# A change to a kernel

A Trainium2 kernel in raw Bass. Each change is traced through the code before it is run; then its result is given, and at the end why.

## The inputs

From the reference program:

~~~python
D_MODEL = 1024
BATCH = 1
SEQ = 512
DEPTH = 2
N_MIXERS = 2
N_A_LAYERS = (DEPTH + 1) // 2
N_B_LAYERS = DEPTH // 2
DIL_CONFIGS = ((128, 1), (512, 4), (2048, 16))
N_GROUPS = len(DIL_CONFIGS)
A_HEADS = 8
A_HEAD_DIM = 128
A_WIDTH = A_HEADS * A_HEAD_DIM
A_QKV_COLS = 3 * N_GROUPS * A_WIDTH
B_HEADS = 8
Q_LORA = 256
KV_LORA = 128
NOPE_DIM = 128
ROPE_DIM = 64
V_DIM = 128
QK_DIM = NOPE_DIM + ROPE_DIM
B_IN_COLS = Q_LORA + KV_LORA + ROPE_DIM
D_FF = 4 * D_MODEL
ROPE_THETA = 10000.0
EPS = 1e-6
Q_BLOCK = 128
NEG_FILL = -1e30
DEPTH_2 = 1
D_MIX = D_MODEL
D_ATTN = D_MIX // 2
D_LRU = D_MIX - D_ATTN
HEAD_DIM = 64
V_DIM_2 = 2 * HEAD_DIM
N_ATTN_HEADS = D_ATTN // V_DIM_2
N_LRU_BLOCKS = 8
LRU_BLOCK = D_LRU // N_LRU_BLOCKS
CONV_WIDTH = 4
CONV_PAD = (CONV_WIDTH // 2, CONV_WIDTH - 1 - CONV_WIDTH // 2)
LRU_C = 8.0
MIX_IN = 3 * D_ATTN + 2 * D_LRU
D_FF_2 = ((8 * D_MODEL // 3 + 127) // 128) * 128
N_SUB = 3
_first_inputs = second_inputs
def setup_inputs(seed=0):
    out = dict(first_inputs(seed))
    for name, value in second_inputs(seed + 1).items():
        if name != "x":
            out[name + "_2"] = value
    return out
def setup_inputs(seed=0):
    import zlib
    import numpy as np
    out = dict(_drawn_inputs(seed))
    spreads = {}
    factors = {'norm_mix': 3.663,
     'a_q_gain': 8.0,
     'a_k_gain': 8.0,
     'b_q_a_gain': 8.0,
     'b_kv_a_gain': 4.324,
     'b_q_gain': 8.0,
     'b_k_gain': 8.0,
     'b_ada_2': 4.08,
     'norm_g_2': 4.033,
     'lru_lambda_2': 25.167,
     'conv_w_2': 5.209,
     'conv_b_2': 8.0,
     'lru_w_gate_2': 5.924,
     'lru_b_gate_2': 8.0}
    for name, (base, spread) in spreads.items():
        noise = np.random.default_rng([zlib.crc32(name.encode()), seed]).standard_normal(out[name].shape)
        drawn = base * np.exp(spread * noise) if base else spread * noise
        out[name] = __import__('jax').numpy.asarray(drawn.astype(out[name].dtype))
    for name, factor in factors.items():
        out[name] = (out[name] * factor).astype(out[name].dtype)
    return out
~~~

## The kernel

This version passes the check below. Parts that the changes do not touch are left out, as marked.

~~~python
from contextlib import ExitStack
import numpy as np
import concourse.bass as bass
from concourse import mybir
F32 = mybir.dt.float32
F32R = mybir.dt.float32r
I32 = mybir.dt.int32
ALU = mybir.AluOpType
ACT = mybir.ActivationFunctionType
AX = mybir.AxisListType
P = 128
T = 512
RES = 4
D = 1024
KT = D // P
UNIT = KT * P
# ... lines 17 to 22 left out
FFN_CHUNKS = 4
HID = 22
HALF = HID // 2
# ... lines 26 to 28 left out
ROW = 4 * T
A_UNITS = HEADS * 9
U_A = 0
U_AO = U_A + A_UNITS
U_F0 = U_AO + KT
U_BIN = U_F0 + FFN_CHUNKS * 16
U_BQ = U_BIN + 4
U_BK = U_BQ + 3
U_BV = U_BK + 1
U_BO = U_BV + 1
U_F1 = U_BO + KT
U_S1 = U_F1 + FFN_CHUNKS * 16
U_MI = U_S1 + 2 * 3 * HALF
# ... lines 42 to 48 stand in the diff
def slot(u):
    if u < R2:
        return u % 3
    if u < R3:
        return (u - R2) % 4
    return ((R3 - R2) % 4 + (u - R3) % 3) % 4
def slot_use(u):
    return sum(slot(v) == slot(u) for v in range(u))
COLS = {}
def _cols():
    n = 0
    for name, width in (("norm_mix", 16), ("norm_ffn", 16), ("a_q_gain", 3), ("a_k_gain", 3),
                        ("b_q_a_gain", 2), ("b_kv_a_gain", 1), ("b_q_gain", 2), ("b_k_gain", 2),
# ... lines 62 to 68 left out
def build(nc, stream, x_in, cols_in, crow_in, lam_in, pos_in, ada_in, gate_in, rope_in, consts_in, mask_in, out, stop="all"):
    with ExitStack() as ctx:
# ... lines 71 to 88 left out
        raw = fixed("raw", [P, 4, UNIT])
        w_hi = fixed("w_hi", [P, 4, UNIT], F32R)
        w_lo = fixed("w_lo", [P, 4, UNIT], F32R)
# ... lines 92 to 143 left out
        s_hi = at("s_hi", [P, HALF, T], arena + 16 * KB, F32R)
        s_lo = at("s_lo", [P, HALF, T], arena + 38 * KB, F32R)
# ... lines 146 to 172 left out
        S = {}
        names = ("gz mm lo hi raw0 raw1 raw2 raw3 x_in0 x_in1 par_in tab_in msk_in pre_a pre_v pre_p btab gw_in cpos_in out_st "
# ... lines 175 to 185 left out
        CREDIT = {"mm": 3, "lo": 3, "A_mx": 2, "A_T": 2, "A_PV": 1, "A_pt": 2, "A_oL": 1,
                  "AD": 3, "ADc": 1, "F_x": 4, "F_s": 2, "F_lo": 2, "B_oL": 1}
        def after(name, idx):
            v = idx + 1 + CREDIT.get(name, 0)
            return S[name], (max(v, 0) if isinstance(v, int) else v)
# ... lines 191 to 196 left out
        def f32(t):
            return t.bitcast(F32)
        def tile_of(t, sl, w):
            return t[:, sl, w * P:(w + 1) * P]
        block = ctx.enter_context(nc.Block())
        def b_out(e):
            def ends_unit(f):
                return (f < 12 and f % 4 == 3) or f in (19, 27)
            if ends_unit(e):
                return after("mm", U_BQ + e // 4 if e < 12 else U_BK if e == 19 else U_BV)
            return after("B_out", sum(not ends_unit(f) for f in range(e)))
        def sum_event(nn, last=True):
            return sum(8 if n in (0, 5, 6) else 2 for n in range(nn + last)) - last
# ... lines 210 to 221 left out
        def sw_out(ph, half, o):
            if o == KT - 1:
                return after("mm", (U_S1, U_S2)[ph] + 33 * half + 32)
            return after("Sw_out", (2 * ph + half) * (KT - 1) + o)
        @block.sync
        def _(sp):
            def load_unit(u, sl, use0):
                sp.wait_ge(*after("lo", u - 3))
                sp.dma_start(raw[:, sl, :], stream[bass.ds(u, 1)].rearrange("a p n -> (a p) n")) \
                  .then_inc(S[f"raw{sl}"], 16)
            def load_ada(c, sl):
                sp.wait_ge(*after("AD", c - 3))
                sp.dma_start(ada_raw[:, sl, :], ada_in[bass.ds(c, 1)].rearrange("a p n -> (a p) n")) \
                  .then_inc(S[f"ada{sl}"], 16)
# ... lines 236 to 240 left out
            for u in range(3):
                load_unit(u, slot(u), 0)
# ... lines 243 to 247 left out
            with sp.Fori(1, A_UNITS // 3) as i:
                for j in range(3):
                    load_unit(i * 3 + j, j, 0)
            for u in range(U_AO, U_F0):
                load_unit(u, slot(u), 0)
            def ffn_loads(layer):
                sp.wait_ge(*after(("A_oL", "B_oL")[layer], HEADS - 1))
                sp.dma_start(crow[:], crow_in).then_inc(S["crow_in"], 16)
                with sp.Fori(0, FFN_CHUNKS) as i:
                    for j in range(16):
                        load_unit((U_F0, U_F1)[layer] + i * 16 + j, slot((U_F0, U_F1)[layer] + j), 0)
# ... lines 259 to 261 left out
            for u in range(U_BIN, U_F1):
                load_unit(u, slot(u), 0)
                if u == U_BIN + 3:
                    sp.wait_ge(*after("F_x", 31))
                    sp.dma_start(b_cos[:], rope_in[2]).then_inc(S["btab"], 16)
                    sp.dma_start(b_sin[:], rope_in[3]).then_inc(S["btab"], 16)
            ffn_loads(1)
            loop = (UNITS - U_S1) // 3
            with sp.Fori(0, loop) as i:
                for j in range(3):
                    load_unit(U_S1 + i * 3 + j, slot(U_S1 + j), 0)
            for u in range(U_S1 + 3 * loop, UNITS):
                load_unit(u, slot(u), 0)
            for k in range(KT):
                sp.wait_ge(*y_added(2, k))
                sp.dma_start(out[:, k, :], x[:, k, :]).then_inc(S["out_st"], 16)
            sp.wait_ge(S["out_st"], 16 * KT)
# ... lines 279 to 297 stand in the diff
                    half = slice(64 * par, 64 * par + 64)
                    pool.wait_ge(*after("P_sq", 4 * i + 2 * par))
# ... lines 300 to 320 stand in the diff
                    pool.wait_ge(*after("M_ge", t - 2))
                nc.gpsimd.tensor_tensor(z, m_gl[:, t, :], m_gl[:, t, :], ALU.mult).then_inc(S["M_gl"], 1)
                pool.wait_ge(*after("M_gl", 3 * t))
# ... lines 324 to 331 stand in the diff
                pool.wait_ge(*after("M_hs", 2 * t))
                pool.wait_ge(*after("M_ge", t))
                nc.gpsimd.tensor_tensor(m_gl[:, t, :].rearrange("p (r i) -> p r i", r=RES),
                                        m_gl[:, t, :].rearrange("p (r i) -> p r i", r=RES),
                                        m_h[:, t, :].rearrange("p (i r) -> p r i", r=RES), ALU.mult).then_inc(S["M_hs"], 1)
                pool.wait_ge(*after("M_hs", 2 * t + 1))
                nc.gpsimd.tensor_scalar(m_gl[:, t, :], m_gl[:, t, :], 0.5, None, ALU.mult).then_inc(S["M_rec"], 1)
            for t in range(4):
# ... lines 340 to 348 stand in the diff
            credits(pe, "mm", "A_T", "A_PV")
            def mm3(o, whi, wlo, xh, xl, start, stop):
                nc.tensor.matmul(o, whi, xh, start=start, stop=False)
                nc.tensor.matmul(o, whi, xl, start=False, stop=False)
                return nc.tensor.matmul(o, wlo, xh, start=False, stop=stop)
            def unit(u, sl, o, xh, xl, ready=None):
                pe.wait_ge(*after("lo", u))
                for k in range(KT):
                    if ready:
                        pe.wait_ge(*ready(k))
                    last = mm3(o, tile_of(w_hi, sl, k), tile_of(w_lo, sl, k), xh[:, k, :], xl[:, k, :], k == 0, k == KT - 1)
                last.then_inc(S["mm"], 1)
            def unit_pair(u, slots, outs, xh, xl, ready):
                pe.wait_ge(*after("lo", u + 1))
                for k in range(KT):
                    pe.wait_ge(*ready(k))
                    for sl, o in zip(slots, outs):
                        last = mm3(o, tile_of(w_hi, sl, k), tile_of(w_lo, sl, k), xh[:, k, :], xl[:, k, :], k == 0, k == KT - 1)
                        if k == KT - 1:
                            last.then_inc(S["mm"], 1)
# ... lines 369 to 381 left out
            def transposes(src, o, n):
                for b in range(n):
                    last = nc.tensor.transpose(o[:, b * P:(b + 1) * P], src[:, b * P:(b + 1) * P], ident[:])
                return last
            def a_post(h, j, par):
# ... lines 387 to 392 left out
                if j < 6:
                    pe.wait_ge(*after("A_sl", 6 * h + j))
                    c = slice((j % 2) * T, (j % 2 + 1) * T)
                    nc.tensor.matmul(bank(7), ones_r[:], w_hi[:, 3, c], start=True, stop=False)
                    nc.tensor.matmul(bank(7), ones_r[:], w_lo[:, 3, c], start=False, stop=True).then_inc(S["A_ms"], 1)
# ... lines 398 to 417 left out
            def a_values(g, r):
# ... lines 419 to 423 left out
                for b in (1, 2):
                    last = nc.tensor.matmul(bank(6, P, r * P), a_v[:, b, r * P:(r + 1) * P], a_pt[:, r, (b + 1) * P:(b + 2) * P],
                                            start=(r == 0 and b == 1), stop=(r == 3 and b == 2), skip_group_check=True)
                if r == 3:
                    out = bank(6).rearrange("p (r i) -> p r i", r=RES)
                    for t in range(4):
                        for c in range(2):
                            u = (t + c) % 4
                            last = nc.tensor.matmul(out[:, :, 32 * t:32 * t + 32], a_v[:, 0, u * P:(u + 1) * P],
                                                    a_pt[:, :, c * P + 32 * t:c * P + 32 * t + 32],
                                                    start=False, stop=(c == 1), skip_group_check=True)
                last.then_inc(S["A_PV"], 1)
            def a_head(h, par, project=True, attend=True):
                for j in range(9):
                    n = 9 * h + j
                    if project:
                        first = not attend
                        if first and j == 0:
                            unit_pair(U_A, (0, 1), (bank(0), bank(1)), h_hi, h_lo, norm_ready(0))
                        elif not first or j >= 2:
# ... lines 444 to 456 left out
            def outward(u0, xh, xl, ready, free, kind, nn):
                pe.wait_ge(*free(1))
                unit_pair(u0, (slot(u0), slot(u0 + 1)), (bank(0), bank(1)), xh, xl, ready)
                for o in range(2, KT):
                    pe.wait_ge(*free(o))
                    unit(u0 + o, slot(u0 + o), bank(o % 4), xh, xl)
                if kind == "Y":
                    collected_sums(kind, nn)
            def ffn(layer, i, first=False, last=False):
                u0 = (U_F0, U_F1)[layer]
                c = 4 * layer + i
                for j in range(16):
                    if first and j in (0, 2):
# ... lines 470 to 476 left out
                    sl = slot(u0 + j)
                    if j == 1:
                        unit_pair(u0 + 16 * i, (slot(u0), sl), (bank(0), bank(1)), *FFN_IN[layer], norm_ready(1 + 2 * layer))
                        if first:
                            collected_sums("N", 1 + 2 * layer)
                    elif 2 <= j < 8:
                        unit(u0 + 16 * i + j, sl, bank(j % 4), *FFN_IN[layer])
                    elif j >= 8:
                        unit(u0 + 16 * i + j, sl, bank(j % 4), f_hi, f_lo,
                             (lambda k: after("F_lo", 8 * c + k)) if j == 8 else None)
                if last and layer == 1:
                    collected_sums("N", 4)
            def swiglu(ph, half):
                u0 = (U_S1, U_S2)[ph] + 33 * half
                c = 2 * ph + half
                for n in range(30):
# ... lines 493 to 495 left out
                    elif e >= 0:
                        pe.wait_ge(*after("Sw_s", HALF * c + e // 2))
# ... lines 498 to 500 left out
                    if n < 2:
                        if n == 1:
                            unit_pair(u0, (slot(u0), slot(u0 + 1)), (bank(0), bank(1)), h_hi, h_lo, norm_ready((4, 6)[ph]))
                        continue
                    if n < 22:
                        unit(u0 + n, slot(u0 + n), o, h_hi, h_lo)
                        continue
                    d = n - 22
                    for k in range(HALF):
                        w = HALF * d + k
                        u = u0 + 22 + w // KT
                        if w % KT == 0:
                            pe.wait_ge(*after("lo", u))
                        if d == 0:
                            pe.wait_ge(*after("Sw_lo", HALF * c + k))
                        m = mm3(o, tile_of(w_hi, slot(u), w % KT), tile_of(w_lo, slot(u), w % KT),
                                s_hi[:, k, :], s_lo[:, k, :], k == 0, k == HALF - 1)
# ... lines 518 to 532 left out
            with pe.Fori(0, 3) as i:
# ... lines 534 to 537 left out
            outward(U_AO, a_oh, a_ol, lambda k: after("A_oL", k), lambda o: after("R_x", o - 4), "N", 1)
            ffn(0, 0, first=True)
            with pe.Fori(1, FFN_CHUNKS - 1) as i:
                ffn(0, i)
            ffn(0, FFN_CHUNKS - 1, last=True)
# ... lines 543 to 548 left out
            unit_pair(U_BIN, (slot(U_BIN), slot(U_BIN + 1)), (bank(0), bank(1)), h_hi, h_lo, norm_ready(2))
            collected_sums("N", 2)
            b_sum(0)
            for o in range(2, 4):
                pe.wait_ge(*after("F_x", 28 + o))
                unit(U_BIN + o, slot(U_BIN + o), bank(o), h_hi, h_lo)
# ... lines 555 to 559 left out
            for e in range(28):
                if e < 12:
                    tiles = [(U_BQ + (2 * e + k) // KT, (2 * e + k) % KT, k) for k in range(2)]
                elif e < 20:
                    tiles = [(U_BK, e - 12, 2)]
                u = tiles[0][0] if e < 20 else U_BV
# ... lines 566 to 569 left out
                pe.wait_ge(*after("lo", u))
# ... lines 571 to 575 left out
                if e < 20:
                    for n, (u, w, k) in enumerate(tiles):
                        m = mm3(o, tile_of(w_hi, slot(u), w), tile_of(w_lo, slot(u), w), b_lh[:, k, :], b_ll[:, k, :],
                                n == 0, n == len(tiles) - 1)
                else:
                    half, tok = divmod(e - 20, 4)
                    c = slice(tok * P, (tok + 1) * P)
                    whi, wlo = (w[:, slot(U_BV), half * 512:(half + 1) * 512] for w in (w_hi, w_lo))
# ... lines 584 to 596 left out
            def b_step(h, par, r, scores=True, turn=True, values=True):
# ... lines 598 to 611 left out
                if values:
# ... lines 613 to 618 left out
                    for b in range(RES):
                        last = nc.tensor.matmul(bank(4 + vp, P, rr * P), b_hv[:, vp, b * P:(b + 1) * P],
                                                b_pt[:, (r - 3) % 2, b * P:(b + 1) * P], start=(b == 0), stop=(b == 3))
                    last.then_inc(S["B_PV"], 1)
            def b_head(h, par, first=False, prepare=True):
                for r in range(4):
                    b_step(h, par, r, turn=not (first and r < 2), values=not (first and r < 3))
# ... lines 626 to 632 left out
            b_head(0, 0, first=True)
            with pe.Fori(0, 3) as i:
# ... lines 635 to 640 left out
            outward(U_BO, h_hi, h_lo, lambda k: after("B_oL", k), lambda o: after("R_x", 8 + o - 4), "N", 3)
            ffn(1, 0, first=True)
            with pe.Fori(1, FFN_CHUNKS - 1) as i:
                ffn(1, i)
            ffn(1, FFN_CHUNKS - 1, last=True)
# ... lines 646 to 670 left out
            for n in range(20):
                if n == 0:
                    unit_pair(U_MI, (slot(U_MI), slot(U_MI + 1)), (bank(0), bank(1)), h_hi, h_lo, norm_ready(5))
                if n >= 2:
                    pe.wait_ge(*after("M_ev", n - 2))
                    unit(U_MI + n, slot(U_MI + n), bank(n % 2), h_hi, h_lo)
# ... lines 677 to 682 left out
            def c_step(m, scores=True, turn=True, values=True):
                if scores:
                    hd, r = divmod(m, 4)
# ... lines 686 to 688 left out
                    for s in range(2):
                        half = slice(64 * s, 64 * s + 64)
                        last = nc.tensor.matmul(bank(2 * (m % 2) + s), m_qk[half, hd, r * P:(r + 1) * P], m_qk[half, 4 + hd, :],
                                                start=True, stop=True)
                    last.then_inc(S["C_S"], 1)
# ... lines 694 to 698 left out
                if values:
                    hd, r = divmod(m - 3, 4)
# ... lines 701 to 705 left out
                    for b in range(RES):
                        last = nc.tensor.matmul(bank(6, P, r * P), m_v[:, hd, b * P:(b + 1) * P],
                                                m_wt[:, (m - 3) % 2, b * P:(b + 1) * P], start=(b == 0), stop=(b == 3))
                    last.then_inc(S["C_PV"], 1)
# ... lines 710 to 721 left out
            outward(U_MO, h_hi, h_lo, mixed, lambda o: after("MO_y", o - 4), "Y", 1)
# ... lines 723 to 726 left out
        def _(act):
            A = nc.scalar.activation
            def split(u, u0=None, more=0):
                u0 = u if u0 is None else u0
                if u0 >= UNITS:
                    return
                act.wait_ge(S[f"raw{slot(u0)}"], 16 * (slot_use(u0) + more + 1))
                act.wait_ge(*after("mm", u - 3))
                A(w_hi[:, slot(u0), :], raw[:, slot(u0), :], ACT.Copy).then_inc(S["hi"], 1)
            def squares(nn, k, src, ready):
                act.wait_ge(*ready)
# ... lines 738 to 740 left out
            def collected_squares(kind, nn, k, src, ready):
                act.wait_ge(*ready)
# ... lines 743 to 749 left out
            def y_squares(yy, k, ready):
                collected_squares("Y", yy, k, y[:, k, :], ready)
# ... lines 752 to 770 left out
            def a_head(h, par, project=True, attend=True, h0=0):
                more = (h - h0) * 3
                for j in range(9):
                    n = 9 * h + j
                    if project:
# ... lines 776 to 789 left out
                        if j < 6:
# ... lines 791 to 795 left out
                            A(w_hi[:, 3, (j % 2) * T:(j % 2 + 1) * T], sq[:, j % 2, :], ACT.Copy).then_inc(S["A_sh"], 1)
# ... lines 797 to 815 left out
            def outward(u0, rx, nn):
                for o in range(KT):
                    split(u0 + o + 2)
# ... lines 819 to 826 left out
            def ffn(layer, i, first=False, last=False):
                u0 = (U_F0, U_F1)[layer]
                c = 4 * layer + i
                for j in range(16):
                    u = u0 + 16 * i + j
                    if first and j == 2:
# ... lines 833 to 835 left out
                    if last:
                        split(u + 2)
                    else:
                        split(u + 2, u0 + j + 2, 4 * i)
# ... lines 840 to 843 left out
                    if 1 <= j < 9:
                        act.wait_ge(*after("F_s", 8 * c + j - 1))
                        if j == 1:
                            act.wait_ge(*after("mm", u0 + 16 * i - 1))
                        A(f_hi[:, j - 1, :], f_s[:, (j - 1) % 2, :], ACT.Copy).then_inc(S["F_hi"], 1)
                    if last and j >= 9:
# ... lines 850 to 852 left out
                if last:
# ... lines 854 to 856 left out
            def swiglu(ph, half):
                u0 = (U_S1, U_S2)[ph] + 33 * half
                c = 2 * ph + half
                act.preload_act_table_set("silu_and_others")
                for j in range(33):
                    split(u0 + j + 2)
                    if j < 22 and j % 2 == 0:
                        q = HALF * c + j // 2
                        act.wait_ge(*after("mm", u0 + j))
                        act.wait_ge(*after("Sw_s", q - 2))
                        A(s_g[:, q % 2, :], bank(j % 6), ACT.Silu).then_inc(S["Sw_g"], 1)
                    if 2 <= j <= 22 and j % 2 == 0:
                        q = HALF * c + j // 2 - 1
                        act.wait_ge(*after("Sw_s", q))
                        if j == 2 and c > 0:
                            act.wait_ge(*after("mm", u0 - 1))
# ... lines 873 to 877 left out
                    for d in range(KT - 1):
                        if half == 1 and 22 + (HALF * d + HALF - 1) // KT == j - 1:
# ... lines 880 to 908 left out
            with act.Fori(0, 3) as i:
# ... lines 910 to 913 left out
            outward(U_AO, ("R_x", 0), 1)
            condition(0)
            ffn(0, 0, first=True)
            with act.Fori(1, FFN_CHUNKS - 1) as i:
                ffn(0, i)
            ffn(0, FFN_CHUNKS - 1, last=True)
            def b_evac(e):
# ... lines 921 to 926 left out
                else:
                    half, tok = divmod(e - 20, 4)
                    dst = b_v[:, tok, half * 512:(half + 1) * 512]
                return dst
            def b_lat_square(o):
                split(U_BIN + o + 2)
# ... lines 933 to 953 left out
            for e in range(0, 28, 2):
                if e in (0, 4, 8, 12, 20):
                    split({0: U_BK - 1, 4: U_BK, 8: U_BV, 12: U_BO, 20: U_BO + 1}[e])
# ... lines 957 to 990 left out
            def b_head(h, par, first=False, prepare=True):
                for r in range(4):
                    if r == 0 and prepare:
                        b_squares(h + 1)
                    b_step(h, par, r, turn=not (first and r < 2))
                    if r == 1 and prepare:
                        b_roots(h + 1)
                    if r == 3 and not first:
# ... lines 999 to 1001 left out
            b_head(0, 0, first=True)
            with act.Fori(0, 3) as i:
# ... lines 1004 to 1009 left out
            outward(U_BO, ("R_x", 8), 3)
            condition(1)
            ffn(1, 0, first=True)
            with act.Fori(1, FFN_CHUNKS - 1) as i:
                ffn(1, i)
            ffn(1, FFN_CHUNKS - 1, last=True)
# ... lines 1016 to 1029 left out
            def m_evac(n):
                u = U_MI + n
# ... lines 1032 to 1113 left out
            act.wait_ge(*after("mm", U_MO - 1))
# ... lines 1115 to 1130 left out
            for o in range(KT):
                split(U_MO + o + 2)
# ... lines 1133 to 1136 left out
            norm(6, U_MO + 7, lambda k: ada_col(2, 0, k))
# ... lines 1138 to 1141 left out
        def _(dve):
            V = nc.vector
            credits(dve, "A_mx", "A_oL", "AD", "ADc", "F_x", "F_s", "F_lo", "B_oL")
            def norm(nn, gain, shift=None, src=None):
                def low(k):
                    dve.wait_ge(*after("N_hi", 8 * nn + k))
                    if shift is None:
                        V.tensor_tensor(h_lo[:, k, :], nrm[:, k % 2, :], f32(h_hi[:, k, :]), ALU.subtract).then_inc(S["N_lo"], 1)
                    else:
                        V.scalar_tensor_tensor(out=h_lo[:, k, :], in0=nrm[:, k % 2, :], scalar=shift(k), in1=f32(h_hi[:, k, :]),
                                               op0=ALU.add, op1=ALU.subtract).then_inc(S["N_lo"], 1)
                dve.wait_ge(*after("N_rst", nn))
                for k in range(KT):
                    if k >= 2:
                        dve.wait_ge(*after("N_lo", 8 * nn + k - 2))
                    V.scalar_tensor_tensor(out=nrm[:, k % 2, :], in0=x[:, k, :], scalar=gain(k), in1=rst[:, 0, :],
                                           op0=ALU.mult, op1=ALU.mult).then_inc(S["N_s"], 1)
                    if k >= 1:
                        low(k - 1)
                low(7)
            def gained_low(nn, k, gain, to=FFN_IN[0]):
                dve.wait_ge(*after("N_hi", 8 * nn + k))
                V.scalar_tensor_tensor(out=to[1][:, k, :], in0=x[:, k, :], scalar=gain, in1=f32(to[0][:, k, :]),
                                       op0=ALU.mult, op1=ALU.subtract).then_inc(S["N_lo"], 1)
            def collect(kind, nn, k):
                dve.wait_ge(*after(kind + "_sq", 8 * nn + k))
# ... lines 1168 to 1173 stand in the diff
                ins.then_inc(S["pre_v"], 1)
# ... lines 1175 to 1180 stand in the diff
            dve.wait_ge(*after("pre_a", 2))
            link(V.tensor_scalar(u_, e_, 1.0, None, ALU.add))
            link(V.tensor_scalar(w_, u_, -1.0, None, ALU.add))
            link(V.tensor_scalar(z_, w_, 0.0, None, ALU.is_equal))
            link(V.tensor_tensor(w_, w_, z_, ALU.add))
            link(V.reciprocal(w_, w_))
            dve.wait_ge(*after("pre_a", 3))
            link(V.tensor_tensor(w_, w_, small[:, 16:24], ALU.mult))
            link(V.tensor_tensor(w_, w_, z_, ALU.add))
            link(V.tensor_tensor(w_, w_, e_, ALU.mult))
            link(V.tensor_scalar(z_, lam, -1.0, 0.0, ALU.mult, ALU.max))
            link(V.tensor_tensor(u_, w_, z_, ALU.add))
# ... lines 1193 to 1195 left out
            link(V.tensor_tensor(small[:, 57:58], small[:, 15:16], small[:, 14:15], ALU.subtract))
# ... lines 1197 to 1200 left out
            def a_rope(h, j, par):
# ... lines 1202 to 1204 left out
                dve.wait_ge(*after("A_rst", q))
                V.scalar_tensor_tensor(out=t1, in0=a_raw[:, (par + j) % 2, :], scalar=gain, in1=rst[:, j % 2, :],
                                       op0=ALU.mult, op1=ALU.mult).then_inc(S["A_qn"], 1)
                dve.wait_ge(*after("A_qn", q))
                V.tensor_tensor(t2, t1, a_cos[:], ALU.mult).then_inc(S["A_rt"], 1)
                V.tensor_tensor(a_t3[0:64, :], nrm[64:128, 0, :], a_sin[64:128, :], ALU.mult).then_inc(S["A_rt"], 1)
                V.tensor_tensor(a_t3[64:128, :], nrm[0:64, 0, :], a_sin[0:64, :], ALU.mult).then_inc(S["A_rt"], 1)
                dve.wait_ge(*after("A_rt", 3 * q + 2))
                if not isinstance(h, int) or h >= 2:
                    dve.wait_ge(*after("A_S", 4 * (h - 1)))
                if j == 3:
                    V.tensor_tensor(a_k0[:, par, 64:64 + T].rearrange("p (i r) -> p r i", r=RES), t2.rearrange("p (r i) -> p r i", r=RES),
# ... lines 1217 to 1225 stand in the diff
                V.tensor_tensor(w_lo[:, 3, c], sq[:, j % 2, :], f32(w_hi[:, 3, c]), ALU.subtract).then_inc(S["A_sl"], 1)
            def a_value(h, j):
                dve.wait_ge(*after("A_vt", 3 * h + j - 6))
                if not isinstance(h, int) or h >= 1:
                    dve.wait_ge(*after("A_PV", 4 * h - 1))
                V.tensor_copy(a_v[:, j - 6, :], bank(7)).then_inc(S["A_V"], 1)
            def a_head(h, par, project=True, attend=True):
                g = h - 1
                for j in range(9):
                    if attend and 1 <= j < 5:
                        m, s = 4 * g + j - 1, (j - 1) % 2
                        dve.wait_ge(*after("A_exp", m))
# ... lines 1238 to 1249 left out
                    if project:
                        low(9 * h + j + 2, (j + 2) % 3)
                    if project and 1 <= j < 7:
                        a_rope(h, j - 1, par)
                    if project and 7 <= j:
                        a_value(h, j - 1)
                    if attend and j == 0:
                        a_value(h - 1, 8)
                    if attend and j == 7:
                        dve.wait_ge(*after("A_oH", g))
                        gg = bass.ds(g, 1)
                        V.tensor_tensor(a_ol[:, gg, :].rearrange("p a n -> p (a n)"), bank(6),
                                        f32(a_oh[:, gg, :]).rearrange("p a n -> p (a n)"), ALU.subtract).then_inc(S["A_oL"], 1)
# ... lines 1263 to 1270 stand in the diff
                a_head(2 * i + 1, 1)
                a_head(2 * i + 2, 0)
            a_head(7, 1)
# ... lines 1274 to 1279 stand in the diff
                        gained_low(nn, o - 1, col("norm_ffn", 4 * (nn - 1) + o - 1), FFN_IN[nn // 2])
                    dve.wait_ge(*after("mm", u0 + o))
                    V.tensor_tensor(x[:, o, :], x[:, o, :], bank(o % 4), ALU.add).then_inc(S["R_x"], 1)
                gained_low(nn, 7, col("norm_ffn", 4 * (nn - 1) + 7), FFN_IN[nn // 2])
            def condition(layer):
                dve.wait_ge(*after("c_silu", 4 * layer))
                V.tensor_scalar(cexp[:], cexp[:], 1.0, None, ALU.add).then_inc(S["c_silu"], 1)
                dve.wait_ge(*after("c_silu", 4 * layer + 1))
                V.reciprocal(cexp[:], cexp[:]).then_inc(S["c_silu"], 1)
                dve.wait_ge(*after("c_silu", 4 * layer + 2))
                V.tensor_tensor(crow[:], crow[:], cexp[:], ALU.mult).then_inc(S["c_silu"], 1)
                dve.wait_ge(*after("c_silu", 4 * layer + 3))
            def ffn(layer, i, last=False):
                u0 = (U_F0, U_F1)[layer]
# ... lines 1294 to 1299 stand in the diff
                        V.tensor_tensor(f_s[:, j % 2, :], f_r[:, j % 2, :], bank(j % 4), ALU.mult).then_inc(S["F_s"], 1)
                    if 1 <= j < 9:
                        dve.wait_ge(*after("F_hi", 8 * c + j - 1))
                        V.tensor_tensor(f_lo[:, j - 1, :], f_s[:, (j - 1) % 2, :], f32(f_hi[:, j - 1, :]), ALU.subtract) \
                         .then_inc(S["F_lo"], 1)
                    if j < ADA_TILES:
                        dve.wait_ge(S[f"ada{j % 3}"], 16 * (3 * c + j // 3 + 1))
                        if j == 0:
                            dve.wait_ge(*after("ADc", c - 1))
                        V.tensor_tensor_reduce(out=ada_raw[:, j % 3, :], in0=ada_raw[:, j % 3, :], in1=crow[:], scale=1.0, scalar=0.0,
                                               op0=ALU.mult, op1=ALU.add, accum_out=small[:, j:j + 1]).then_inc(S["AD"], 1)
                    if j == 10:
                        dve.wait_ge(*after("AD", ADA_TILES * c + ADA_TILES - 1))
                        V.tensor_copy(ada[:, bass.ds(ADA_TILES * c, ADA_TILES)], small[:, 0:ADA_TILES]).then_inc(S["ADc"], 1)
                    if last and j >= 10:
                        collect("N", 2 + 2 * layer, j - 9)
                    if last and j >= 9 and layer == 0:
# ... lines 1317 to 1321 left out
                        if j == 8:
                            dve.wait_ge(*after("N_rst", 1 + 2 * layer))
                        dve.wait_ge(*after("F_x", 8 * c + o - 1))
                        V.tensor_tensor(nrm[:, 1, :], down, rst[:, 1, :], ALU.mult).then_inc(S["F_t"], 1)
                        dve.wait_ge(*after("F_t", 8 * c + o))
                        V.tensor_tensor(x[:, o, :], x[:, o, :], nrm[:, 1, :], ALU.add).then_inc(S["F_x"], 1)
                if last and layer == 0:
                    gained_low(2, 7, col("norm_mix", 15))
            outward(U_AO, 1)
            condition(0)
            with dve.Fori(0, FFN_CHUNKS - 1) as i:
                ffn(0, i)
# ... lines 1334 to 1339 stand in the diff
                b_latent(o)
            for t in range(3):
                if t == 2:
                    b_latent(3)
                dve.wait_ge(*after("BI_rst", max(t - 1, 0)))
                if t == 2:
                    dve.wait_ge(*after("BI_lo", 0))
                gain = col("b_q_a_gain", t) if t < 2 else col("b_kv_a_gain")
                V.scalar_tensor_tensor(out=nrm[:, t % 2, :], in0=b_lat[:, t, :], scalar=gain, in1=rst[:, t // 2, :],
                                       op0=ALU.mult, op1=ALU.mult).then_inc(S["BI_s"], 1)
                dve.wait_ge(*after("BI_hi", t))
                V.tensor_tensor(b_ll[:, t, :], nrm[:, t % 2, :], f32(b_lh[:, t, :]), ALU.subtract).then_inc(S["BI_lo"], 1)
            def b_rope(c):
# ... lines 1353 to 1359 left out
                V.tensor_tensor(dst, b_tmp[:], b_cos[:], ALU.mult).then_inc(S["B_t"], 1)
                dve.wait_ge(*after("B_rot", c))
                V.tensor_tensor(nrm[:, 0, :], bank(7), b_sin[:], ALU.mult).then_inc(S["B_t"], 1)
                dve.wait_ge(*after("B_t", 2 * c + 1))
                V.tensor_tensor(dst, dst, nrm[:, 0, :], ALU.add)
            dve.wait_ge(S["btab"], 32)
            for e in range(1, 28, 2):
                if e < 8:
                    dst = b_qn[:, e, :]
                elif e < 12:
                    dst = b_qr[:, e - 8, :]
                elif e < 20:
# ... lines 1372 to 1377 stand in the diff
                    b_rope({11: 0, 13: 1, 17: 2, 19: 3, 23: 4}[e])
            def head_tile(t, h):
                return t[:, h, :] if isinstance(h, int) else t[:, bass.ds(h, 1), :].rearrange("p a n -> p (a n)")
            def b_prepare(h, par):
                half = slice(64 * par, 64 * par + 64)
                dve.wait_ge(*after("P_rst", 2 * h))
                V.scalar_tensor_tensor(out=b_hq[:, par, 0, :], in0=head_tile(b_qn, h), scalar=col("b_q_gain", 0), in1=rst[:, 0, :],
                                       op0=ALU.mult, op1=ALU.mult).then_inc(S["P_op"], 1)
                V.tensor_tensor(b_hq[half, par, 1, :], b_qr[half, bass.ds((h - par) // 2, 1), :].rearrange("p a n -> p (a n)"),
                                rst[half, 0, :], ALU.mult).then_inc(S["P_op"], 1)
                dve.wait_ge(*after("P_rst", 2 * h + 1))
                V.scalar_tensor_tensor(out=b_hk[:, par, 0, :], in0=head_tile(b_kn, h), scalar=col("b_k_gain", 0), in1=rst[:, 1, :],
# ... lines 1390 to 1410 left out
            def b_output(h, par):
                dve.wait_ge(*after("B_oH", h))
                V.tensor_tensor(head_tile(h_lo, h), bank(4 + par), f32(head_tile(h_hi, h)), ALU.subtract).then_inc(S["B_oL"], 1)
            def b_head(h, par, first=False, prepare=True):
                for r in range(4):
# ... lines 1416 to 1418 left out
                    elif not first:
# ... lines 1420 to 1426 left out
                    if r == 3 and not first:
                        b_output(h - 1, 1 - par)
            b_key_sum(0)
            dve.wait_ge(*after("mm", U_BV))
            b_prepare(0, 0)
            b_value(0, 0)
            b_head(0, 0, first=True)
            with dve.Fori(0, 3) as i:
# ... lines 1435 to 1439 left out
            outward(U_BO, 3)
            condition(1)
            with dve.Fori(0, FFN_CHUNKS - 1) as i:
# ... lines 1443 to 1472 left out
                step(V.tensor_scalar(c_ang[:], c_ang[:], col("freq"), None, ALU.mult))
            def reduced(s):
                red = c_red[:, s, :]
                step(V.tensor_scalar(c_k[:], c_ang[:], 0.15915494309189535, 0.25 * (1 - s), ALU.mult, ALU.add))
                step(V.tensor_scalar(c_k[:], c_k[:], ROUND, None, ALU.add))
                step(V.tensor_scalar(c_k[:], c_k[:], -ROUND, None, ALU.add))
                for n, part in enumerate(TWO_PI):
                    step(V.scalar_tensor_tensor(out=red, in0=c_k[:], scalar=-part, in1=c_ang[:] if n == 0 else red,
                                                op0=ALU.mult, op1=ALU.add))
                if s == 0:
                    step(V.tensor_scalar(red, red, 1.5707963267948966, None, ALU.add))
                V.tensor_scalar(red, red, -3.1415925, 3.1415925, ALU.max, ALU.min).then_inc(S["tb_v"], 1)
# ... lines 1485 to 1495 stand in the diff
                        reduced(jj // 2 - 2)
                    dve.wait_ge(*after("Sw_g", q))
                    dve.wait_ge(*after("mm", u0 + 2 * jj + 1))
                    if jj >= 2:
# ... lines 1500 to 1508 stand in the diff
                    o = bank((22 + d) % 6)
                    if half == 0:
                        V.tensor_copy(y[:, d, :], o).then_inc(S["Sw_y"], 1)
                    else:
                        V.tensor_tensor(y[:, d, :], y[:, d, :], o, ALU.add).then_inc(S["Sw_y"], 1)
            def post_norm(yy):
                dve.wait_ge(*after("Y_rst", yy))
                for k in VECTOR_TILES:
                    V.tensor_tensor(y[:, k, :], y[:, k, :], rst[:, 1, :], ALU.mult).then_inc(S["Y_x"], 1)
                    dve.wait_ge(*y_added(yy, k, 0))
                    V.tensor_tensor(x[:, k, :], x[:, k, :], y[:, k, :], ALU.add).then_inc(S["Y_x"], 1)
            swiglu(0, 0)
# ... lines 1521 to 1558 left out
                dve.wait_ge(*after("M_sqrt", e))
                dve.wait_ge(*after("M_bx", 2 * e))
                V.tensor_tensor(m_b[:, t, :], m_b[:, t, :], m_m[:, t, :], ALU.mult).then_inc(S["M_bx"], 1)
            def m_scan(d, t):
                e = 4 * d + t
                dve.wait_ge(*after("M_bx", 2 * e + 1))
                if d == 0:
                    V.tensor_tensor_scan(m_h[:, t, :], m_a[:, t, :], m_b[:, t, :], 0.0, ALU.mult, ALU.add).then_inc(S["M_h"], 1)
                else:
                    V.tensor_tensor_scan(m_m[:, t, ::-1], m_a[:, t, ::-1], m_b[:, t, ::-1], 0.0, ALU.mult, ALU.add) \
                     .then_inc(S["M_h"], 1)
            def m_gelu(t):
                dve.wait_ge(*after("M_th", t))
# ... lines 1572 to 1577 stand in the diff
                    for t in range(4):
                        m_inputs(1, t)
                if n >= 16:
                    dve.wait_ge(*after("M_vt", n - 16))
                    V.tensor_copy(m_v[:, n - 16, :], bank(7)).then_inc(S["M_V"], 1)
                if 4 <= n < 8:
                    m_conv(n - 4)
                if n in (8, 10, 14, 15):
                    m_gelu((8, 10, 14, 15).index(n))
                if n == 11:
                    for t in range(4):
                        m_squash(0, t)
                if n in (12, 13):
# ... lines 1591 to 1618 left out
            def c_low(hd):
                dve.wait_ge(*after("C_hi", hd))
                V.tensor_tensor(h_lo[:, hd, :], nrm[:, hd % 2, :], f32(h_hi[:, hd, :]), ALU.subtract).then_inc(S["C_lo"], 1)
            for m in range(17):
                if m < 16:
                    c_max(m)
                if m >= 1:
                    c_weights(m - 1)
                if m % 2 and m < 8:
                    m_scan(1, m // 2)
                if m >= 9 and m % 4 == 1:
                    c_norm(m // 4 - 2)
                if m >= 10 and m % 4 == 2:
                    c_low(m // 4 - 2)
            c_norm(2)
            c_low(2)
# ... lines 1635 to 1640 stand in the diff
                V.tensor_copy(y[:, o, :], bank(o % 4)).then_inc(S["MO_y"], 1)
            post_norm(1)
            norm(6, ada_col(2, 1), ada_col(2, 0))
            swiglu(1, 0)
            swiglu(1, 1)
            post_norm(2)
def table(d):
    freqs = np.float32(10000.0) ** (-np.arange(0, d, 2, dtype=np.float32) / np.float32(d))
    ang = np.arange(T, dtype=np.float32)[None, :] * freqs[:, None]
    return np.cos(ang).astype(np.float32), np.sin(ang).astype(np.float32)
def by_residue(a):
    return np.ascontiguousarray(a.reshape(a.shape[:-1] + (T // RES, RES)).swapaxes(-1, -2).reshape(a.shape))
def constants():
# ... lines 1654 to 1656 left out
    for m in range(P):
        b, w = divmod(m, 64)
# ... lines 1659 to 1690 left out
def kernel(**inputs):
# ... lines 1692 to 1714 left out
    def swiglu_units(w_in, w_out):
        up = units_by_column(w_in).reshape(2, HID, P, UNIT)
        down = tiles(w_out)
        for c in range(2):
            parts.append(up[:, HALF * c:HALF * (c + 1)].transpose(1, 0, 2, 3).reshape(-1, P, UNIT))
            parts.append(units_of(down[HALF * c:HALF * (c + 1)].transpose(1, 0, 2, 3).reshape(-1, P, P)))
# ... lines 1721 to 1726 left out
    assert stream.shape == (UNITS, P, UNIT), stream.shape
# ... lines 1728 to 1768 left out
~~~

## The check

Each version is built for the chip and then run in the instruction-level simulator with its race detector on. The run must end, and the outputs must be finite and agree with the reference within bounds. A version can fail by a data race, a semaphore race, a deadlock, NaN or inf, wrong values, a read of memory that it has not written, or a refusal by the build. The simulator fills memory that was never written with NaN and refuses most reads of bytes that still belong to an earlier tile. The race detector takes semaphore waits and drains, with what follows from them, as order. Queue order serves between TensorE's matmuls and transposes, except in the row-tile case below; on another engine it does not order a compute instruction's write after an earlier compute instruction's read, whatever the distance. It also counts as data races, when nothing orders them, two engines on one PSUM bank and 32-partition quadrant, reads included; two matmuls from different row tiles of one tiling mode into one bank and quadrant; and two Pool instructions in which different Q7 cores both read or both write the same 16 partitions, the cores being counted from each operand's start partition. A wait on an engine's compute instruction covers its earlier compute instructions. Most reads of SBUF or PSUM bytes last written under another tensor's name are refused, padding included.

## Change 1, to the kernel above

~~~diff
--- before.py
+++ after.py
@@ -42,7 +42,6 @@
 U_MO = U_MI + 20
 U_S2 = U_MO + KT
 UNITS = U_S2 + 2 * 3 * HALF
-GELU = U_MI + 6
 PRE_V = 16
 R2 = U_AO
 R3 = U_S1
@@ -279,19 +278,6 @@
         @block.gpsimd
         def _(pool):
             credits(pool, "lo")
-            def low(u, sl):
-                pool.wait_ge(*after("hi", u))
-                nc.gpsimd.tensor_tensor(w_lo[:, sl, :], raw[:, sl, :], f32(w_hi[:, sl, :]), ALU.subtract) \
-                  .then_inc(S["lo"], 1)
-            def lows(first, end, n):
-                turns = (end - first) // n
-                with pool.Fori(0, turns) as i:
-                    for j in range(n):
-                        low(first + i * n + j, slot(first + j))
-                for u in range(first + turns * n, end):
-                    low(u, slot(u))
-            pool.wait_ge(*after("lo", U_AO + 1))
-            lows(U_AO + 2, U_BO + 2, 4)
             pool.wait_ge(*after("B_sqr", 3))
             with pool.Fori(0, HEADS // 2) as i:
                 for par in range(2):
@@ -300,21 +286,14 @@
                     nc.gpsimd.tensor_tensor(sq[half, 0, :], sq[half, 0, :],
                                             b_sqr[half, bass.ds(i, 1), :].rearrange("p a n -> p (a n)"), ALU.add) \
                       .then_inc(S["P_sa"], 1)
-            lows(U_BO + 2, R3, 4)
             def post_norm(yy):
                 pool.wait_ge(*after("Y_rst", yy))
                 for k in POOL_TILES:
                     nc.gpsimd.tensor_tensor(y[:, k, :], y[:, k, :], rst[:, 1, :], ALU.mult).then_inc(S["Y_p"], 1)
                     pool.wait_ge(*y_added(yy, k, 0))
                     nc.gpsimd.tensor_tensor(x[:, k, :], x[:, k, :], y[:, k, :], ALU.add).then_inc(S["Y_p"], 1)
-            lows(R3, U_MI + 2, 3)
             post_norm(0)
-            lows(U_MI + 2, GELU, 4)
-            for u in range(GELU, GELU + 9):
-                low(u, slot(u))
-                t, odd = divmod(u - GELU, 2)
-                if t == 4 or odd:
-                    continue
+            for t in range(4):
                 z = m_wt[:, t % 2, :]
                 pool.wait_ge(*after("M_ev", 4 + t))
                 if t >= 2:
@@ -324,8 +303,6 @@
                 nc.gpsimd.tensor_scalar(z, z, 0.044715, 1.0, ALU.mult, ALU.add).then_inc(S["M_gl"], 1)
                 pool.wait_ge(*after("M_gl", 3 * t + 1))
                 nc.gpsimd.tensor_tensor(z, z, m_gl[:, t, :], ALU.mult).then_inc(S["M_gl"], 1)
-            for u in range(GELU + 9, U_MO + 2):
-                low(u, slot(u))
             for t in range(4):
                 pool.wait_ge(*after("M_h", 4 + t))
                 nc.gpsimd.tensor_tensor(m_h[:, t, :], m_h[:, t, :], m_m[:, t, :], ALU.add).then_inc(S["M_hs"], 1)
@@ -340,9 +317,7 @@
                 pool.wait_ge(*after("M_rh", t))
                 nc.gpsimd.tensor_tensor(h_lo[:, 4 + t, :], m_gl[:, t, :], f32(h_hi[:, 4 + t, :]), ALU.subtract) \
                   .then_inc(S["M_rl"], 1)
-            lows(U_MO + 2, U_S2 + 2, 3)
             post_norm(1)
-            lows(U_S2 + 2, UNITS, 3)
             post_norm(2)
         @block.tensor
         def _(pe):
@@ -1168,6 +1143,9 @@
                 if k >= 2:
                     dve.wait_ge(*collected(kind, nn, k - 1))
                 V.tensor_tensor(nrm[:, 0, :], sq[:, 0, :] if k == 1 else nrm[:, 0, :], sq[:, k % 2, :], ALU.add).then_inc(S[kind + "_ac"], 1)
+            def low(u, sl):
+                dve.wait_ge(*after("hi", u))
+                V.tensor_tensor(w_lo[:, sl, :], raw[:, sl, :], f32(w_hi[:, sl, :]), ALU.subtract).then_inc(S["lo"], 1)
             pre = [0]
             def link(ins):
                 pre[0] += 1
@@ -1175,6 +1153,8 @@
                 dve.wait_ge(S["pre_v"], pre[0])
             dve.wait_ge(S["par_in"], 48)
             link(V.tensor_tensor(small[0:64, 12:14], small[0:64, 8:12:2], small[0:64, 9:12:2], ALU.mult))
+            low(0, 0)
+            low(1, 1)
             norm(0, lambda k: col("norm_mix", k))
             e_, u_, w_, z_ = small[:, 24:32], small[:, 32:40], small[:, 40:48], small[:, 48:56]
             lam = cols[:, COLS["lru_lambda"][0]:COLS["lru_lambda"][0] + 8]
@@ -1217,9 +1197,6 @@
                                     a_t3[:].rearrange("p (r i) -> p r i", r=RES), ALU.add).then_inc(S["A_rope"], 1)
                 else:
                     V.tensor_tensor(a_qk[:, par, j if j < 3 else j - 1, :], t2, a_t3[:], ALU.add).then_inc(S["A_rope"], 1)
-            def low(u, sl):
-                dve.wait_ge(*after("hi", u))
-                V.tensor_tensor(w_lo[:, sl, :], raw[:, sl, :], f32(w_hi[:, sl, :]), ALU.subtract).then_inc(S["lo"], 1)
             def a_square_low(h, j):
                 dve.wait_ge(*after("A_sh", 6 * h + j))
                 c = slice((j % 2) * T, (j % 2 + 1) * T)
@@ -1263,8 +1240,6 @@
             V.memset(a_k0[:, :, 0:64], 0.0)
             V.memset(a_k0[:, :, 64 + T:], 0.0).then_inc(S["A_pad"], 1)
             dve.wait_ge(S["tab_in"], 16 * 4)
-            low(0, 0)
-            low(1, 1)
             a_head(0, 0, attend=False)
             dve.wait_ge(S["msk_in"], 16)
             with dve.Fori(0, 3) as i:
@@ -1274,6 +1249,7 @@
             a_head(8, 0, project=False)
             def outward(u0, nn):
                 for o in range(KT):
+                    low(u0 + o + 2, slot(u0 + o + 2))
                     if o >= 2:
                         collect("N", nn, o - 1)
                     if o >= 1:
@@ -1294,6 +1270,7 @@
                 c = 4 * layer + i
                 for j in range(16):
                     u = u0 + 16 * i + j
+                    low(u + 2, slot(u + 2) if last else slot(u0 + j + 2))
                     if j < 8:
                         dve.wait_ge(*after("F_r", 8 * c + j))
                         dve.wait_ge(*after("F_lo", 8 * c + j - 2))
@@ -1334,6 +1311,7 @@
             ffn(0, FFN_CHUNKS - 1, True)
             dve.wait_ge(*after("N_rst", 2))
             def b_latent(o):
+                low(U_BIN + o + 2, slot(U_BIN + o + 2))
                 dve.wait_ge(*after("mm", U_BIN + o))
                 V.tensor_tensor(b_lat[:, o, :], bank(o), rst[:, 1, :], ALU.mult).then_inc(S["BI_ev"], 1)
             for o in range(3):
@@ -1372,6 +1350,9 @@
                     dst = b_kn[:, e - 12, :]
                 else:
                     dst = b_v[:, (e - 20) % 4, (e - 20) // 4 * 512:((e - 20) // 4 + 1) * 512]
+                if e in (1, 5, 9, 13, 21):
+                    u = {1: U_BK - 1, 5: U_BK, 9: U_BV, 13: U_BO, 21: U_BO + 1}[e]
+                    low(u, slot(u))
                 dve.wait_ge(*b_out(e))
                 V.tensor_copy(dst, bank(e % 4)).then_inc(S["B_ed"], 1)
                 if e in (11, 13, 17, 19, 23):
@@ -1485,11 +1466,18 @@
             def swiglu(ph, half):
                 c = 2 * ph + half
                 u0 = (U_S1, U_S2)[ph] + 33 * half
-                def low(q, jj):
+                def product_low(q, jj):
                     dve.wait_ge(*after("Sw_hi", q))
                     V.tensor_tensor(s_lo[:, jj, :], s_s[:, q % 2, :], f32(s_hi[:, jj, :]), ALU.subtract).then_inc(S["Sw_lo"], 1)
+                ready = u0 + 2
+                def lows(end):
+                    nonlocal ready
+                    while ready < min(end, UNITS):
+                        low(ready, slot(ready))
+                        ready += 1
                 for jj in range(HALF):
                     q = HALF * c + jj
+                    lows(u0 + 2 * jj + 3)
                     if c == 0 and jj == 2:
                         angles()
                     if c == 0 and jj in (4, 6):
@@ -1500,9 +1488,11 @@
                         dve.wait_ge(*after("Sw_lo", q - 2))
                     V.tensor_tensor(s_s[:, q % 2, :], s_g[:, q % 2, :], bank((2 * jj + 1) % 6), ALU.mult).then_inc(S["Sw_s"], 1)
                     if jj >= 1:
-                        low(q - 1, jj - 1)
-                low(HALF * c + HALF - 1, HALF - 1)
+                        product_low(q - 1, jj - 1)
+                    lows(u0 + 2 * jj + 4)
+                product_low(HALF * c + HALF - 1, HALF - 1)
                 for d in range(KT):
+                    lows(min(u0 + 25 + (HALF * d + HALF - 1) // KT, u0 + 35))
                     if half == 1 and d >= 2:
                         collect("Y", 2 * ph, d - 1)
                     dve.wait_ge(*sw_out(ph, half, d))
@@ -1572,6 +1562,7 @@
                 V.scalar_tensor_tensor(out=m_gl[:, t, :], in0=m_wt[:, t % 2, :], scalar=1.0, in1=m_gl[:, t, :],
                                        op0=ALU.add, op1=ALU.mult).then_inc(S["M_ge"], 1)
             for n in range(20):
+                low(U_MI + n + 2, slot(U_MI + n + 2))
                 if 8 <= n < 16:
                     m_rope(n)
                 if n == 19:
@@ -1635,6 +1626,7 @@
             c_norm(3)
             c_low(3)
             for o in range(KT):
+                low(U_MO + o + 2, slot(U_MO + o + 2))
                 if o >= 2:
                     collect("Y", 1, o - 1)
                 dve.wait_ge(*after("mm", U_MO + o))
~~~

### Trace

1. The hunks, in order.
 - Constant `GELU` is removed.
 - Pool loses `low`, `lows`, the wait `after("lo", U_AO + 1)` and every weight-residual subtraction from U_AO+2 to UNITS-1. It keeps `credits(pool, "lo")`, the `P_sa` adds, the three post_norms, the GELU polynomial (now `for t in range(4)`) and the M_hs/M_rec/M_rl work.
 - Vector: `low` is defined near the top, and `low(0, 0)`, `low(1, 1)` move from after the tab_in wait to before `norm(0, ...)`.
 - Vector gets `low` calls in outward, ffn, b_latent, the e loop, swiglu, the n loop of 20 and the final MO loop. Buffers: raw, w_hi, w_lo. Semaphores: hi, lo.
 - In swiglu the local `low(q, jj)` becomes `product_low`, and a local `lows(end)` with `nonlocal ready` appears.

2. Is each unit lowered exactly once, in order? A_UNITS = 72, so U_AO = 72.
 - a_head gives 9h+j+2, from 2 to 73 = U_AO+1.
 - outward gives U_AO+2..U_AO+9 = U_F0+1.
 - ffn gives u+2 over 64 units, U_F0+2..U_BIN+1.
 - b_latent(0..3) gives U_BIN+2..U_BIN+5 = U_BQ+1. Then e=1: U_BK-1 = U_BQ+2; e=5: U_BK; e=9: U_BV; e=13: U_BO; e=21: U_BO+1.
 - outward(U_BO) and ffn(1) reach U_S1+1.
 - Each swiglu starts at u0+2 and ends at u0+34, which is the next block's u0+1. The 20-loop gives U_MI+2..U_MO+1, the MO loop U_MO+2..U_S2+1, and the last swiglu stops at UNITS.
 No gap and no duplicate, so `after("lo", u)` = u+4 with credit 3 keeps its meaning.

3. Slots. In a Fori chunk the slot is `slot(u0 + j + 2)`. Sixteen units per chunk is a multiple of 4, so the slot repeats. The last chunk uses `slot(u + 2)` with an integer i, which crosses U_S1 correctly. `slot(u+2)` is evaluated only when `last` is true, so no register enters Python's comparison. Closed.

4. Names. `norm` on Vector has its own inner `low(k)`, and its `low(k - 1)` and `low(7)` resolve there. swiglu would have shadowed the outer name with two arguments of another meaning; all its product uses are renamed. `ready` is bound in swiglu before `lows` is called. Closed.

5. Buffer reuse. `split(u)` waits mm(u-3) before writing w_hi; the load of u waits lo(u-3) before writing raw. With three slots those cover u-3, with four they cover u-4 as well. `low(u)` waits hi(u), hence mm(u-3), so the PE reads of the old w_lo are over. PE itself waits lo before its mm, so mm(u-3) also means that Vector's read of w_hi is complete. w_lo slot 3 was last written by a_square_low; unit U_AO+3 waits mm(U_AO), and a wait on PE covers its earlier reads. The operands are three SBUF tensors with all 128 partitions, legal on Vector; both inputs start in partition 0, so the quadrant hang in the Trainium skill's Vector engine page does not arise.

6. Could Vector now block on a hi that needs a later Vector instruction? outward at o: low(u0+o+2) needs mm(u0+o-1). PE needs for that the evacuation of o-5, already issued. o=0 needs mm(u0-1) only. For ffn, j=8: mm of j=7, bank 3, last freed by F_s of j=3. j=9: mm of j=8 needs F_lo 0..7, the last issued at j=8. j=13: mm of j=12 in bank 0 needs the evacuation of j=8, already issued. Next chunk, j=1: mm of its j=0 needs lo of its j=1, issued at the prior j=15. No cycle.

7. Region B. b_latent(1): low(U_BIN+3) needs ACT past the square of latent 0, whose BI_ev was issued. The load of U_BIN+4 waits F_x 31, issued before b_latent(0). e=5: low(U_BK) needs ACT's split at e=4 and mm(U_BQ), which ends at e=3. e=9: mm(U_BQ+1) ends at e=7, bank 3, evacuated for e=3 by Vector. e=13: mm(U_BQ+2) at e=11. e=21: mm(U_BK) at e=19, freed by e=15. The ACT body between is left out; the printed split positions are one iteration ahead of Vector each time.

8. swiglu up part. jj=0: low(u0+2), then the product, then low(u0+3), whose split is ACT's j=1. ACT at j=2 needs Sw_s(q0), issued in jj=0. jj=5: low(u0+12) needs mm(u0+9) and ACT's j=9 done, whose Sw_hi needed Sw_s(3), issued. jj=10 ends with low(u0+23). `product_low` for the eleventh tile needs ACT j=22, which first splits u0+24 on mm(u0+21); that is available.

9. swiglu down part. d=0: end is u0+26, so low 24 and 25; hi(25) needs mm(u0+22), complete at w=7 inside d=0, with all Sw_lo issued before. d=1: low 26 needs mm(u0+23), w=15, inside d=1. d=5: end u0+33, low 31 and 32; 32 is split at ACT j=30, and ACT has by then taken y tile d=4 at j=29, whose Sw_y was issued at Vector's d=4. Its square buffer needs the collect of tile 2, already issued (collects reach tile 3 by d=4). d=7: end min(u0+35) so 34, needing mm(u0+31), w=79, inside d=7. The +2 jump at d=5 is the tight point, and it closes.

10. MI and MO loops. At n, low(U_MI+n+2) needs mm(U_MI+n-1), which needs M_ev(n-3) from ACT. ACT's m_evac body is mostly left out, so its exact split place is unseen. At MO, o=0 needs mm(U_MO-1), and o=5 needs mm(U_MO+4), bank 0, freed by MO_y(0). Closed on the printed lines.

11. Did Pool lose an order it relied on? GELU t=0 waits M_ev(4), hence mm(U_MI+4), stronger than the mm(U_MI+3) from hi(GELU). t=2 loses mm(U_MI+7), but its m_wt slot is protected by `after("M_ge", t - 2)`. The h_lo write waits M_rh, which follows ACT's `after("mm", U_MO - 1)`. post_norm waits Y_rst, after the sums and y writes. P_sa waits B_sqr and P_sq. The removed wait lo(U_AO+1) ordered Pool's increments behind Vector's; Pool now makes none but the credits.

12. The early low(0), low(1). Could ACT's split(0) come after its norm 0 high parts, which wait for Vector's N_s? That would deadlock; the ACT prologue is left out, so no printed line shows it. The loads of 0..2 need only the credits. The lo credit on Pool against Vector's first increments: load 0 waits lo >= 1 and low(0) follows that load through hi, so a credit posted as one increment is ordered before; the body of `credits` is left out.

13. Weighing. Counts, slots, buffer reuse and queue cycles all close on the printed lines. The riskiest new accesses are low(0) before norm(0), not fully visible, and low(u0+32) at d=5, closed by ACT's `22 + (HALF * d + HALF - 1) // KT == j - 1`. The forecast is a pass; the remaining risk is a deadlock at the start.

Verdict before the run: it passes the check (chance of passing: 80 in 100).

### Result

The version passed the check. It also gave the right result on a Trainium2 chip.

## Why change 1 passed

A near version deadlocked:

~~~text
DeadlockException: Deadlock detected!
simulate(): machine quiescent with 26 timeline(s) still parked — deadlock:
  core 0 I-13387: parked on SemWait { wait: SyncWait { sync_type: semaphore, id: 101, ant_name: Some("mm"), wait_mode: sem_ge_imm, wait_value: Some(295), wait_reg: None }, receive_overhead_ns: 8 }
  core 0 I-16812: parked on SemWait { wait: SyncWait { sync_type: semaphore, id: 103, ant_name: Some("hi"), wait_mode: sem_ge_imm, wait_value: Some(295), wait_reg: None }, receive_overhead_ns: 7 }
[cut]
~~~

From that version to this one:

~~~diff
--- before.py
+++ after.py
@@ -1493,5 +1493,5 @@
                 product_low(HALF * c + HALF - 1, HALF - 1)
                 for d in range(KT):
-                    lows(min(u0 + 22 + (HALF * d + HALF - 1) // KT + 2, u0 + 35))
+                    lows(min(u0 + 25 + (HALF * d + HALF - 1) // KT, u0 + 35))
                     if half == 1 and d >= 2:
                         collect("Y", 2 * ph, d - 1)
~~~

The easiest place to break is the end of `lows` in the down part of `swiglu`. Each half starts at `ready = u0 + 2`, so the previous half must reach u0+34, and `end` is exclusive. At d=7, (11·7+10)//8 = 10, so `lows(min(u0 + 25 + ..., u0 + 35))` ends at u0+35 and lowers u0+34.

The near version's end was u0+34, so u0+34 was never lowered. Its first two halves (u0 = 225 and 258) skip units 259 and 292.

The message fits by count. `U_MI` is 291. After `low(293)` the increments are 294 − 2 = 292, and with 3 credits `lo` stands at 295. `unit_pair(U_MI, ...)` waits `after("lo", 292)`, which is 296. Unit 291's `mm` therefore never comes. ACT's `m_evac(0)` waits `mm` ≥ 295, and `low(294)` waits `hi` ≥ 295: the two printed waits. The `lo` wait itself is in the cut part, so that third link is likely.

The single skip of unit 259 did not stop the run, because `low(260)` raised `lo` to the 263 that the pair wanted. The rule comes from the code: a counting semaphore stands for a unit number only if every unit is incremented exactly once.

The trace in hindsight. Step 2 decided it, with "ends at u0+34, which is the next block's u0+1"; step 9 supplied the bounds, and both recount correctly.

Step 8 is false in "ACT's j=9 done, whose Sw_hi needed Sw_s(3)": the branch requires `j % 2 == 0`, so that high part belongs to j=8. The conclusion stands.

Steps 7, 10 and 12 rested on left-out lines: ACT's latent squares, `m_evac`, the ACT prologue and `credits`. Step 6 took the F_x evacuation point from lines mostly left out. The pass settles all of these for the simulator, and the chip run gave the right result too.

To carry over. When per-unit work that increments a counting semaphore moves into several loops on another engine, list the first and last unit of each loop, exclusive ends included, and check that each loop ends where the next begins.
